# A change to a kernel

A Trainium2 kernel in Tile. Each change is traced through the code before it is run; then its result is given, and at the end why.

## The reference

~~~python
import numpy as np
def setup_inputs():
    batch, seq, hidden = 16, 512, 768
    return {
        "x": np.random.randn(batch, seq, hidden).astype(np.float32),
        "w_qkv": np.random.randn(hidden, 3 * hidden).astype(np.float32),
    }
def reference(x: np.ndarray, w_qkv: np.ndarray) -> np.ndarray:
    qkv = np.matmul(x, w_qkv)
    hidden = x.shape[-1]
    q = qkv[..., :hidden]
    k = qkv[..., hidden:2*hidden]
    v = qkv[..., 2*hidden:]
    return np.stack([q, k, v], axis=0).astype(np.float32)
import numpy as _np_drawn
_drawn = setup_inputs
def setup_inputs():
    _np_drawn.random.seed(16434884)
    return _drawn()
~~~

## The kernel

This version passes the check below.

~~~python
from contextlib import ExitStack
import concourse.bass as bass
import concourse.tile as tile
from concourse import mybir
from concourse.masks import make_identity
from concourse._compat import with_exitstack
@with_exitstack
def kernel_body(
    ctx: ExitStack,
    tc: tile.TileContext,
    x: bass.AP,
    w_qkv: bass.AP,
    out: bass.AP,
):
    nc = tc.nc
    P = 128
    G = 32
    B, T, H = x.shape
    M = B * T
    K = H
    N3 = w_qkv.shape[1]
    KT = K // P
    KH = KT // 2
    KC = K // 4
    NP = M // (2 * P)
    CB = 512
    REM = N3 - 4 * CB
    Q_OFF = (0, 2 * CB + REM)
    R_OFF = 2 * CB
    fp32 = mybir.dt.float32
    f32r = mybir.dt.float32r
    bf16 = mybir.dt.bfloat16
    ident = mybir.ActivationFunctionType.Identity
    add = mybir.AluOpType.add
    sub = mybir.AluOpType.subtract
    x_flat = x.rearrange("b t h -> (b t) h")
    out_flat = out.rearrange("s b t h -> s (b t) h")
    ctx.enter_context(tc.manual_schedule())
    w_pool = ctx.enter_context(tc.tile_pool(name="w", bufs=1))
    tq_pool = ctx.enter_context(tc.tile_pool(name="tq", bufs=2))
    bt_pool = ctx.enter_context(tc.tile_pool(name="bt", bufs=1))
    o_pool = ctx.enter_context(tc.tile_pool(name="o", bufs=5))
    st_pool = ctx.enter_context(tc.tile_pool(name="st", bufs=3))
    or_pool = ctx.enter_context(tc.tile_pool(name="or", bufs=2))
    xin_pool = ctx.enter_context(tc.tile_pool(name="xin", bufs=3))
    xf_pool = ctx.enter_context(tc.tile_pool(name="xf", bufs=2))
    xb_pool = ctx.enter_context(tc.tile_pool(name="xb", bufs=4))
    rem_pool = ctx.enter_context(tc.tile_pool(name="rem", bufs=1))
    s_pool = ctx.enter_context(tc.tile_pool(name="s", bufs=2))
    ps_pool = ctx.enter_context(tc.tile_pool(name="ps", bufs=8, space=bass.MemoryType.PSUM))
    tiny = w_pool.tile([P, 1], fp32, name="tiny")
    eye = w_pool.tile([P, 176], bf16, name="eye")[:, :P]
    w_rem = [w_pool.tile([P, KH, REM], bf16, name="w_rem0"), None]
    b1 = [w_pool.tile([P, KT, CB], bf16, name=f"b1_{q}") for q in range(2)]
    b22 = [w_pool.tile([P, KH, CB], f32r, name=f"b22_{q}") for q in range(2)]
    t_0 = w_pool.tile([P, 4, KH, CB], f32r, name="t_0")
    w_rem[1] = rem_pool.tile([P, KH, REM], bf16, name="w_rem1")
    ts = [[t_0[:, n] for n in range(4)], None]
    both = bt_pool.tile([P, 2, KH * CB], fp32, name="both", tag="both")
    st_first = both[:, 0].rearrange("p (j n) -> p j n", j=KH)
    bt = both[:, 1].bitcast(bf16).rearrange("p (j n) -> p j n", j=KT)
    def load_w(dst, j0, nj, off, cols):
        rows = w_qkv.rearrange("(p j) n -> p j n", j=KT)
        nc.sync.dma_start(dst, rows[:, j0:j0 + nj, off:off + cols])
    stage = {}
    def load_blocks(q, c, nj=KH):
        if q == 0:
            t = tq_pool.tile([P, KT, CB], fp32, name="st0", tag="tq")
            for j in range(0, KT, nj):
                load_w(t[:, j:j + nj], j, nj, Q_OFF[q] + c * CB, CB)
            stage[q, 0, c], stage[q, 1, c] = t[:, :KH, :], t[:, KH:, :]
        else:
            for h in range(2):
                if c == 0 and h == 0:
                    t = st_first
                else:
                    t = st_pool.tile([P, KH, CB], fp32, name="st1", tag="st")[:]
                load_w(t, h * KH, KH, Q_OFF[q] + c * CB, CB)
                stage[q, h, c] = t
    def sum_w(q, n):
        t1, t2, t3, t4 = ts[q]
        o, in0, in1 = {
            1: (t1, stage[q, 0, 1], stage[q, 0, 0]),
            2: (t2, stage[q, 1, 1], t1),
            3: (t3, stage[q, 1, 1], stage[q, 0, 1]),
            4: (t4, stage[q, 1, 0], t2),
        }[n]
        nc.vector.tensor_tensor(o, in0, in1, op=sub)
    xin, xf, xb, sr = {}, {}, {}, {}
    def load_x_half(p, h, eng):
        rows = x_flat[p * 2 * P:(p + 1) * 2 * P, :].rearrange("(g b) k -> b g k", b=G)
        for i in (2 * h, 2 * h + 1):
            eng.dma_start(xin[p][i * G:(i + 1) * G], rows[:, :, i * KC:(i + 1) * KC])
    def load_x_rows(p, parts=range(8)):
        if p not in xin:
            xin[p] = xin_pool.tile([P, 2 * P // G, KC], fp32, name="xin")
        rows = x_flat[p * 2 * P:(p + 1) * 2 * P, :].rearrange("(g b) k -> b g k", b=G)
        for n in parts:
            r, i = divmod(n, 4)
            gs = slice(r * P // G, (r + 1) * P // G)
            nc.sync.dma_start(
                xin[p][i * G:(i + 1) * G, gs], rows[:, gs, i * KC:(i + 1) * KC]
            )
    def load_x(p, other):
        xin[p] = xin_pool.tile([P, 2 * P // G, KC], fp32, name="xin")
        load_x_half(p, 0, nc.sync)
        if other is not None:
            load_x_half(p, 1, other)
    def transpose(p, parts=1, which=None):
        if p not in xf:
            xf[p] = xf_pool.tile([P, KT, 2 * P], fp32, name="xf")
        turned = xf[p][:].rearrange("p j (g b) -> p g j b", b=G)
        rows = xin[p][:].rearrange("p g (a j) -> p g j a", a=G)
        n = 2 * P // G // parts
        for i in range(parts) if which is None else (which, ):
            g = i * n
            nc.vector.transpose(turned[:, g:g + n], rows[:, g:g + n])
    def load_rows(p):
        xin[p] = xin_pool.tile([P, 2, K], fp32, name="xin")
        rows = x_flat[p * 2 * P:(p + 1) * 2 * P, :]
        nc.sync.dma_start(xin[p][:], rows.rearrange("(r m) k -> m r k", m=P))
    xc, turned_rows = {}, {}
    def shared_cast(dst, src, n):
        nc.vector.tensor_copy(out=dst[:, :n], in_=src[:, :n])
        nc.scalar.activation(dst[:, n:], src[:, n:], ident)
    def cast_row(p, r, n):
        if p not in xc:
            xc[p] = s_pool.tile([P, 2, K], bf16, name="xc", tag="s")
        shared_cast(xc[p][:, r], xin[p][:, r], n)
    def turn_row(p, r):
        if r == 0:
            xb[p] = xb_pool.tile([P, KT, 2 * P], bf16, name="xb", tag="xb")
        cols = xc[p][:, r, :].rearrange("m (p j) -> m j p", j=KT)
        ps = ps_pool.tile([P, KT, P], bf16, name="ps")
        for j in range(KT):
            nc.tensor.transpose(ps[:, j, :], cols[:, j, :], eye)
        turned_rows[p, r] = ps
    def copy_row(p, r, h, eng):
        n = slice(h * KH, (h + 1) * KH)
        dst, src = xb[p][:, n, r * P:(r + 1) * P], turned_rows[p, r][:, n, :]
        if eng is nc.scalar:
            eng.activation(dst, src, ident)
        else:
            eng.tensor_copy(out=dst, in_=src)
    def round_x(p):
        xb[p] = xb_pool.tile([P, KT, 2 * P], bf16, name="xb", tag="xb")
        nc.gpsimd.tensor_copy(out=xb[p][:], in_=xf[p][:])
    act, dve = nc.scalar, nc.vector
    def round_row(p, r, eng):
        n = slice(r * P, (r + 1) * P)
        if r == 0:
            xb[p] = xb_pool.tile([P, KT, 2 * P], bf16, name="xb", tag="xb")
        if eng is act:
            eng.activation(xb[p][:, :, n], xf[p][:, :, n], ident)
        else:
            eng.tensor_copy(out=xb[p][:, :, n], in_=xf[p][:, :, n])
    def sums_x(p, eng=None):
        t = xf[p]
        a11, a12 = t[:, :KH, :P], t[:, KH:, :P]
        a21, a22 = t[:, :KH, P:], t[:, KH:, P:]
        s = s_pool.tile([P, 5, KH, P], f32r, name="s")
        sr[p] = s
        sums = {
            1: lambda g: g.tensor_tensor(s[:, 1], a21, a22, op=add),
            2: lambda g: g.tensor_tensor(s[:, 2], s[:, 1], a11, op=sub),
            3: lambda g: g.tensor_tensor(s[:, 3], a11, a21, op=sub),
            0: lambda g: g.tensor_copy(out=s[:, 0], in_=a22),
            4: lambda g: g.tensor_tensor(s[:, 4], a12, s[:, 2], op=sub),
        }
        if eng is not None:
            return sums
        for n in (1, 2, 3, 0, 4):
            sums[n](nc.gpsimd)
    class Quad:
        pass
    def quad(p, q, pool=o_pool, tag="o"):
        u = Quad()
        u.p, u.q = p, q
        u.o = pool.tile([P, 2, 2 * CB], fp32, name="o", tag=tag)
        u.x = u.y = u.z = None
        return u
    def product(u, n, ps, start):
        t1, t2, t3, t4 = ts[u.q]
        if n <= 2:
            h = (n - 1) * KH
            lhs = [xb[u.p][:, h + j, :P] for j in range(KH)]
            rhs = [b1[u.q][:, h + j, :] for j in range(KH)]
        else:
            k, t = {3: (4, b22[u.q][:]), 4: (0, t4), 5: (1, t1), 6: (2, t2), 7: (3, t3)}[n]
            lhs = [sr[u.p][:, k, j, :] for j in range(KH)]
            rhs = [t[:, j, :] for j in range(KH)]
        for j in range(KH):
            nc.tensor.matmul(
                ps[:], lhs[j], rhs[j],
                start=(start and j == 0), stop=(j == KH - 1), skip_group_check=True,
            )
    def bank():
        return ps_pool.tile([P, CB], fp32, name="ps")
    def evacuate(u):
        nc.scalar.activation(u.o[:, 0, :CB], u.x[:], ident)
    def do(u, n, out=True):
        c11, c12 = u.o[:, 0, :CB], u.o[:, 0, CB:]
        c21, c22 = u.o[:, 1, :CB], u.o[:, 1, CB:]
        if n == 1:
            u.x = bank()
            product(u, 1, u.x, True)
            if out:
                evacuate(u)
        elif n == 2:
            u.z = bank()
            product(u, 2, u.z, True)
            nc.vector.tensor_tensor(c11, c11, u.z[:], op=add)
        elif n == 6:
            first = u.x is None
            if first:
                u.x = bank()
            product(u, 6, u.x, first)
            nc.scalar.activation(c12, u.x[:], ident)
        elif n == 5:
            u.y = bank()
            product(u, 5, u.y, True)
            if u.p == NP - 1:
                nc.scalar.activation(c22, u.y[:], ident)
        elif n == 7:
            product(u, 7, u.x, False)
            if u.p == NP - 1:
                nc.vector.tensor_tensor(c22, c22, u.x[:], op=add)
            else:
                nc.scalar.activation(c22, u.x[:], ident)
                nc.vector.tensor_tensor(c22, c22, u.y[:], op=add)
        elif n == 4:
            product(u, 4, u.x, False)
            nc.scalar.activation(c21, u.x[:], ident)
        elif n == 3:
            product(u, 3, u.y, False)
            nc.vector.tensor_tensor(c12, c12, u.y[:], op=add)
    def rows_of(s, p, lo, hi):
        return out_flat[s, p * 2 * P:(p + 1) * 2 * P, lo:hi].rearrange("(r m) n -> m r n", m=P)
    def store_quad(u):
        if u.q == 0:
            nc.sync.dma_start(rows_of(0, u.p, 0, H), u.o[:, :, :H])
            nc.sync.dma_start(rows_of(1, u.p, 0, 2 * CB - H), u.o[:, :, H:])
        else:
            part = 2 * H - Q_OFF[1]
            nc.sync.dma_start(rows_of(1, u.p, H - part, H), u.o[:, :, :part])
            nc.sync.dma_start(rows_of(2, u.p, 0, H), u.o[:, :, part:])
    def rem_row(p, r, ps):
        for j in range(KT):
            nc.tensor.matmul(
                ps, xb[p][:, j, r * P:(r + 1) * P], w_rem[j // KH][:, j % KH, :],
                start=(j == 0), stop=(j == KT - 1), skip_group_check=True,
            )
    def rem(p, eng=nc.sync, between=None):
        ps = ps_pool.tile([P, 2, REM], fp32, name="ps")
        rem_row(p, 0, ps[:, 0, :])
        if between is not None:
            between()
        rem_row(p, 1, ps[:, 1, :])
        def copied():
            o = or_pool.tile([P, 2, REM], fp32, name="orem")
            act.activation(o[:], ps[:], ident)
            return lambda: eng.dma_start(rows_of(1, p, R_OFF - H, R_OFF - H + REM), o[:])
        return copied
    def two(a, b, early, u=None):
        do(a, 1)
        do(b, 1, u is None)
        if u is None:
            early()
            rem(a.p)()()
        else:
            middle(u)
            copied = rem(a.p, between=lambda: third(u))
            evacuate(b)
            early()
            copied()()
            fourth(u)
            load_x(a.p + 3, nc.sync)
        do(a, 2)
        do(b, 2)
        summed(a, b)
    def summed(a, b, between={}, store=True):
        parts = {7: (1, CB, 2 * CB), 4: (1, 0, CB), 3: (0, CB, 2 * CB)}
        for i, (u, n) in enumerate(
            ((a, 6), (b, 6), (a, 5), (a, 7), (b, 5), (b, 7), (a, 4), (a, 3), (b, 4), (b, 3))
        ):
            do(u, n)
            if store == "parts" and n in parts:
                store_cols(u, *parts[n], nc.sync)
            elif n == 3 and store:
                store_quad(u)
            between.get(i, lambda: None)()
    def add_first(u):
        c12, c21, c22 = u.o[:, 0, CB:], u.o[:, 1, :CB], u.o[:, 1, CB:]
        u.z = bank()
        product(u, 1, u.z, True)
        for c in (c22, c12, c21):
            dve.tensor_tensor(c, c, u.z[:], op=add)
    def add_second(u):
        product(u, 2, u.z, False)
        act.activation(u.o[:, 0, :CB], u.z[:], ident)
        store_quad(u)
    def plain(a, b, c, d, early, rem_c, stored=False):
        add_first(a)
        add_first(b)
        rem(a.p)()()
        do(c, 1)
        do(d, 1)
        early()
        rem_c()
        do(c, 2)
        do(d, 2)
        add_second(a)
        add_second(b)
        if stored:
            for u in (c, d):
                store_cols(u, 0, 0, CB, nc.sync)
    def store_cols(u, r, lo, hi, eng):
        c = Q_OFF[u.q] + lo
        n = hi - lo
        row = (2 * u.p + r) * P
        src = u.o[:, r, lo:hi]
        left = (c // H + 1) * H - c
        if left >= n:
            dst = out_flat[c // H, row:row + P, c % H:c % H + n]
        else:
            assert 2 * left == n
            first = out_flat[c // H, row:row + P, c % H:H]
            dst = bass.AP(first.tensor, first.offset, [[H, P], [M * H - H + left, 2], [1, left]])
            src = src.rearrange("m (s n) -> m s n", s=2)
        eng.dma_start(dst, src)
    def rem_stored(p, r):
        ps = bank()
        rem_row(p, r, ps[:, :REM])
        o = or_pool.tile([P, 2, REM], fp32, name="orem")
        half = REM // 2
        nc.scalar.activation(o[:, 0, :half], ps[:, :half], ident)
        nc.vector.tensor_copy(out=o[:, 0, half:], in_=ps[:, half:REM])
        row = (2 * p + r) * P
        nc.scalar.dma_start(out_flat[1, row:row + P, R_OFF - H:R_OFF - H + REM], o[:, 0, :])
    def last(a, b):
        do(a, 1)
        do(b, 1)
        rem_stored(a.p, 0)
        for u in (a, b):
            do(u, 2)
            store_cols(u, 0, 0, CB, nc.sync)
        do(a, 6)
        do(b, 6)
        for u in (a, b):
            do(u, 5)
            do(u, 7)
            store_cols(u, 1, CB, 2 * CB, nc.sync)
        for u in (a, b):
            do(u, 4)
            store_cols(u, 1, 0, CB, nc.scalar if u is a else nc.sync)
            do(u, 3)
            store_cols(u, 0, CB, 2 * CB, nc.sync)
        rem_stored(a.p, 1)
    ND = 2
    zero = xb_pool.tile([P, CB], bf16, name="zero", tag="xb")
    nc.vector.memset(zero[:], 0.0)
    load_rows(0)
    nc.scalar.activation(tiny[:], zero[:, :1], ident)
    make_identity(nc, eye)
    load_rows(1)
    load_blocks(0, 0, 1)
    load_blocks(0, 1)
    st_rem = o_pool.tile([P, KT, REM], fp32, name="str", tag="o")
    load_x_rows(2, (0, ))
    load_w(st_rem[:], 0, KT, R_OFF, REM)
    load_x_rows(2, range(1, 8))
    load_blocks(1, 0)
    def busy(n):
        ps = bank()
        for _ in range(n):
            nc.tensor.matmul(ps[:], zero[:, :P], zero[:], start=True, stop=True)
    def cast_j(q, c, w, j, eng=act):
        src = stage[q, j // KH, c][:, j % KH, :]
        if eng is act:
            eng.activation(w[:, j, :], src, ident)
        else:
            eng.tensor_copy(out=w[:, j, :], in_=src)
    quads = {}
    def block(q, c, w, groups, between={}):
        ps = {}
        late = []
        def finish(n):
            p, r = divmod(n, 2)
            u = quads[p, q]
            act.activation(u.o[:, r, c * CB:(c + 1) * CB], ps[n][:], ident)
        for i, (js, tiles) in enumerate(groups):
            for n in tiles:
                p, r = divmod(n, 2)
                if n not in ps:
                    ps[n] = bank()
                for j in js:
                    nc.tensor.matmul(
                        ps[n][:], xb[p][:, j, r * P:(r + 1) * P], w[:, j, :],
                        start=(j == 0), stop=(j == KT - 1), skip_group_check=True,
                    )
                if KT - 1 not in js:
                    continue
                if (p, q) not in quads:
                    quads[p, q] = quad(p, q)
                late.append(lambda n=n: finish(n))
            between.get(i, lambda: None)()
        return late
    def halves(tiles):
        return [(range(h * KH, (h + 1) * KH), tiles) for h in range(2)]
    def middle(u):
        do(u, 6)
        do(u, 5)
        act.activation(u.o[:, 1, CB:], u.y[:], ident)
    def third(u):
        c22 = u.o[:, 1, CB:]
        product(u, 7, u.x, False)
        dve.tensor_tensor(c22, c22, u.x[:], op=add)
        do(u, 3)
    def fourth(u):
        do(u, 4)
        store_quad(u)
    def ahead(p, reversed_pair):
        transpose(p)
        if reversed_pair:
            sums_x(p)
            round_x(p)
        else:
            round_x(p)
            sums_x(p)
    singles = [((0, ), (0, 1)), ((0, ), (2, 3))]
    singles += [((j, ), range(4)) for j in range(1, KT)]
    busy(10)
    for r in range(2):
        cast_row(0, r, K // 2)
    for r in range(2):
        turn_row(0, r)
        copy_row(0, r, 0, dve)
    busy(2)
    for r in range(2):
        cast_row(1, r, 480)
    for r in range(2):
        turn_row(1, r)
    shared_cast(b1[0][:, 0], stage[0, 0, 0][:, 0, :], 288)
    copy_row(1, 0, 0, dve)
    copy_row(1, 1, 0, act)
    cast_j(0, 0, b1[0], 1, dve)
    for p, r in ((0, 0), (0, 1), (1, 0), (1, 1)):
        copy_row(p, r, 1, act)
    for j in range(2, KT):
        cast_j(0, 0, b1[0], j, dve)
    late0 = block(0, 0, b1[0], singles)
    cast_j(0, 1, bt, 0, dve)
    cast_j(0, 1, bt, 1, act)
    cast_j(0, 1, bt, 2, dve)
    sum_w(0, 1)
    late0[0]()
    cast_j(0, 1, bt, 3, act)
    cast_j(0, 1, bt, 4, dve)
    cast_j(0, 1, bt, 5, act)
    sum_w(0, 2)
    for f in late0[1:]:
        f()
    dve.tensor_copy(out=w_rem[0][:], in_=st_rem[:, :KH])
    nc.gpsimd.tensor_copy(out=w_rem[1][:], in_=st_rem[:, KH:])
    nc.gpsimd.tensor_copy(out=b22[0][:], in_=stage[0, 1, 1])
    late = block(0, 1, bt, [((j, ), range(4)) for j in range(KT)])
    rems = [rem(p) for p in range(2)]
    transpose(2, 2)
    late[0]()
    late[1]()
    round_row(2, 0, act)
    rem_stores = [rems[0]()]
    late[2]()
    round_row(2, 1, act)
    sums = sums_x(2, dve)
    sums[0](nc.gpsimd)
    sums[1](dve)
    sums[2](dve)
    sum_w(0, 3)
    sums[3](dve)
    sums[4](dve)
    u = quad(2, 0)
    do(u, 1)
    late[3]()
    rem_stores.append(rems[1]())
    load_blocks(1, 1)
    for store in rem_stores:
        store()
    load_x_rows(3)
    for p in range(2):
        store_quad(quads[p, 0])
    load_x(4, nc.sync)
    do(u, 2)
    cast_j(1, 0, b1[1], 0)
    rem2 = rem(2)
    middle(u)
    cast_j(1, 0, b1[1], 1)
    store2 = []
    def rest():
        sum_w(0, 4)
        third(u)
        for j in range(2, KT):
            cast_j(1, 0, b1[1], j)
        for j in range(KH):
            cast_j(1, 1, bt, j)
        store2.append(rem2())
    def end():
        fourth(u)
        store2[0]()
        for j in range(KH, KT):
            cast_j(1, 1, bt, j)
    slices = [((j, ), range(4)) for j in range(KT)]
    late = block(1, 0, b1[1], slices, {0: rest, 3: end})
    t_1 = [tq_pool.tile([P, 2, KH, CB], f32r, name=f"t_1{n}", tag="tq") for n in range(2)]
    ts[1] = [t_1[n // 2][:, n % 2] for n in range(4)]
    for f in late:
        f()
    sum_w(1, 1)
    sum_w(1, 2)
    transpose(3, 2)
    round_row(3, 0, nc.gpsimd)
    nc.gpsimd.tensor_copy(out=b22[1][:], in_=stage[1, 1, 1])
    round_row(3, 1, act)
    sums_x(3)
    sum_w(1, 3)
    sum_w(1, 4)
    for f in block(1, 1, bt, halves(range(4))):
        f()
    for p in range(2):
        store_quad(quads[p, 1])
    u2 = quad(2, 1, bt_pool, "both")
    do(u2, 1)
    do(u2, 2)
    def load_next(p, other):
        if p < NP:
            load_x(p, other)
    def early():
        ahead(ND + 2, False)
        load_x(ND + 3, nc.sync)
    two(quad(ND + 1, 0), quad(ND + 1, 1), early, u2)
    def early():
        ahead(ND + 3, True)
        load_x(ND + 5, nc.sync)
    two(quad(ND + 2, 0), quad(ND + 2, 1), early)
    transpose(ND + 4, 2, 0)
    for p in range(ND + 3, NP - 1, 2):
        first = p == ND + 3
        def turned():
            transpose(p + 1, 2, 1)
            round_x(p + 1)
            sums_x(p + 1)
        def early():
            ahead(p + 2, p + 2 < NP - 1)
            load_next(p + 4, nc.scalar)
        if not first:
            turned()
        load_next(p + 3, nc.sync)
        a, b = quad(p, 0), quad(p, 1)
        summed(a, b, {5: turned} if first else {}, False)
        c, d = quad(p + 1, 0), quad(p + 1, 1)
        final = p + 3 >= NP
        plain(a, b, c, d, early, lambda: rem(c.p)()(), final)
        summed(c, d, {} if final else {0: lambda: transpose(p + 3, 2, 0)}, "parts" if final else True)
    last(quad(NP - 1, 0), quad(NP - 1, 1))
_INS = ['x', 'w_qkv']
_OUTS = [((3, 16, 512, 768), 'float32')]
def kernel(**inputs):
    import numpy as _np
    import concourse.bacc as _bacc
    import concourse.tile as _tile
    from concourse import mybir as _mybir
    from concourse.bass_utils import run_bass_kernel_spmd as _run
    nc = _bacc.Bacc("TRN2", target_bir_lowering=False, num_devices=1)
    arrays, args = {}, []
    for name in _INS:
        a = _np.ascontiguousarray(inputs[name])
        if a.dtype.kind in "iu":
            a = a.astype(_np.int64)
        arrays[f"in_{name}_dram"] = a
        args.append(nc.dram_tensor(f"in_{name}_dram", a.shape, _mybir.dt.from_np(a.dtype), kind="ExternalInput").ap())
    for i, (shape, dtype) in enumerate(_OUTS):
        dt = _mybir.dt.from_np(_np.dtype(dtype))
        args.append(nc.dram_tensor(f"out_{i}_dram", shape, dt, kind="ExternalOutput").ap())
    with _tile.TileContext(nc) as tc:
        kernel_body(tc, *args)
    r = _run(nc, [arrays], core_ids=[0])
    got = tuple(r.results[0][f"out_{i}_dram"] for i in range(len(_OUTS)))
    return got[0]
~~~

## The check

Each version is built for the chip and then run in the instruction-level simulator with its race detector on. The run must end, and the outputs must be finite and agree with the reference within bounds. A version can fail by a data race, a semaphore race, a deadlock, NaN or inf, wrong values, a read of memory that it has not written, or a refusal by the build. The simulator fills memory that was never written with NaN and refuses most reads of bytes that still belong to an earlier tile. Tile gives a tile its slot at its first write; tiles of one tag take their slots in the order in which the code first writes them, while other ready work may be reordered; a deadlock over slots is found when the kernel is built.

## Change 1, to the kernel above

~~~diff
--- before.py
+++ after.py
@@ -434,7 +434,7 @@
         cast_row(0, r, K // 2)
     for r in range(2):
         turn_row(0, r)
-        copy_row(0, r, 0, dve)
+        copy_row(0, r, 0, (dve, nc.gpsimd)[r])
     busy(2)
     for r in range(2):
         cast_row(1, r, 480)
~~~

### Trace

1. The diff has one hunk, in the start-up loop `for r in range(2): turn_row(0, r); copy_row(0, r, 0, ...)`. The fourth argument changes from `dve` to `(dve, nc.gpsimd)[r]`. For r = 0 the engine stays the Vector engine; for r = 1 it becomes GpSimd. The buffers touched are `turned_rows[0, 1]` (tag `ps`, a PSUM tile `[P, KT, P]` bf16) as source and `xb[0][:, 0:3, 128:256]` (tag `xb`, SBUF) as destination. No shape, tag, index or semaphore is named by the edit.

2. Which instruction does the new argument produce? `copy_row` computes `n = slice(h * KH, (h + 1) * KH)`; with H = 768, KT = 6 and KH = 3, so h = 0 gives `slice(0, 3)`. The destination is `xb[0][:, 0:3, r * P:(r + 1) * P]`, and the source is `turned_rows[0, r][:, 0:3, :]`. The branch is `if eng is nc.scalar: eng.activation(...)`, `else: eng.tensor_copy(out=dst, in_=src)`. For r = 1, `eng` is `nc.gpsimd`, so the else branch issues `nc.gpsimd.tensor_copy(out=dst, in_=src)`.

3. Where does the source live? `turn_row` writes `ps = ps_pool.tile([P, KT, P], bf16, name="ps")` through `nc.tensor.transpose(ps[:, j, :], cols[:, j, :], eye)` and stores it with `turned_rows[p, r] = ps`. The pool is `tc.tile_pool(name="ps", bufs=8, space=bass.MemoryType.PSUM)`. Per partition the tile holds 6 × 128 × 2 = 1536 bytes, inside one 2048-byte bank. The operand `src` is therefore a PSUM operand, with no SBUF copy in between.

4. May GpSimd read it? The Trainium skill's page on PSUM says that GpSimd can reach PSUM neither for reading nor for writing, and that a GpSimd instruction with a PSUM operand is rejected by the compiler back end's verifier with "GPSIMD Instructions cannot access PSUM". The question is then whether something reroutes the copy. Engine choice is left to the scheduler only for `nc.any` operations; here the engine is named explicitly as `nc.gpsimd`, and the body also enters `tc.manual_schedule()`. No printed line moves the copy to another engine.

5. Is the branch really reached? The loop runs r = 0 and r = 1 at trace time in plain Python, with no condition around it. On the first trip the tuple selects `dve`; on the second and last trip index 1 selects `nc.gpsimd`. The instruction is emitted on every build, independent of data.

6. Do the other GpSimd copies contradict this? `nc.gpsimd.tensor_copy(out=w_rem[1][:], in_=st_rem[:, KH:])` reads `o_pool` SBUF. `nc.gpsimd.tensor_copy(out=b22[0][:], in_=stage[0, 1, 1])` reads `tq_pool` SBUF. `round_x` reads `xf[p]`, also SBUF, and `sums_x` works on `xf` and `s`, both SBUF. Each of these keeps away from PSUM, whereas the other PSUM readers (`evacuate`, `finish`, the other `copy_row` calls, `rem` and `rem_stored` among them) use the Scalar or Vector engine. The changed copy is the only GpSimd access to a `ps` tile.

7. Names and order: `dve` is bound by `act, dve = nc.scalar, nc.vector` above the loop, and `nc.gpsimd` exists, so Python raises no name error. `xb[0]` is allocated in `turn_row(0, 0)` before either copy, and the r = 1 columns 128:256 for j = 0..2 are still written before `block(0, 0, ...)` names them. The later `copy_row(0, 1, 1, act)` covers j = 3..5, disjoint from 0..2. The element count of 3 × 128 per partition matches on both sides, and both dtypes are bf16. Ordering between the GpSimd write and the matmul read would be supplied by the dependency tracking, so no race or stale read is suggested.

8. Slots: the `xb` and `ps` tags keep the same first writes in the same order, since `turn_row` does the allocation and TensorE the first write of `ps`. For `xb[0]` the first write is still the r = 0 copy on the Vector engine. Nothing here points to a slot cycle.

9. Weighing: the only fault found is a GpSimd read of a PSUM tile, emitted unconditionally, and it is met when the kernel is built, before any simulated instruction could race or give wrong values. Data flow, shapes and slots are otherwise intact. The forecast is a refusal by the build over the operand's memory for that engine.

Verdict before the run: the build refuses it (chance of passing: 2 in 100).

### Result

The version was refused by the build.

~~~text
ValueError: I-170 (InstTensorCopy): ins[0], tensor 'ps_163', is in PSUM, which the Pool engine (nc.gpsimd) cannot read or write, and the compiler refuses it. Issue this instruction on nc.vector or nc.scalar, or give it a tensor in SBUF
  line 585, in kernel: kernel_body(tc, *args)
  line 437, in kernel_body: copy_row(0, r, 0, (dve, nc.gpsimd)[r])
  line 144, in copy_row: eng.tensor_copy(out=dst, in_=src)
~~~

## Trying a fix

Steps 3 and 4 found this fault: tensor 'ps_163' is `turned_rows[0, 1]`, and I-170 is the `tensor_copy` that line 437 issues through line 144. To stay off Vector, as the change does, the r = 1 copy needs another engine that reads PSUM, which leaves `act`, chosen at the call.

~~~diff
--- before.py
+++ after.py
@@ -435,5 +435,5 @@
     for r in range(2):
         turn_row(0, r)
-        copy_row(0, r, 0, (dve, nc.gpsimd)[r])
+        copy_row(0, r, 0, (dve, act)[r])
     busy(2)
     for r in range(2):
~~~

The r = 1 copy becomes an `activation` with `ident`, the form that `copy_row(1, 1, 0, act)` already uses on such a tile. It waits only for `turn_row(0, 1)`, whose casts stand earlier on both engines, so no cycle of waits appears. It writes the same disjoint bytes of `xb[0]`, and the bank's readers are ordered by dependency tracking. Slots and first writes stay as they were. The remaining risk, a second hidden fault, looks small. Chance of passing: 96 in 100.

The patched version passed the check.

The run confirms that the build accepts the r = 1 copy on the Scalar engine and that the outputs agree; the patched version was not run on a chip. The patch cures the fault. It keeps the copy off the Vector engine but gives up GpSimd as its engine, and Scalar's share of `cast_row(1, r, 480)` now stands behind it in that engine's order.

## Why change 1 failed

The deciding rule is that GpSimd can neither read nor write PSUM; the message and the Trainium skill's PSUM page both state it. The destination in `xb[0]` is SBUF and plays no part. In the kernel before the change the same copy ran on `dve`, an engine that may read PSUM, so these lines met no such refusal.

On a chip. The build refuses this version, so no program exists and nothing reaches a chip.

The trace in hindsight. Steps 3 and 4 decided it, and both hold. The count 6 × 128 × 2 = 1536 bytes, within a 2048-byte bank, holds too. So does step 6's claim that this is the only GpSimd access to a `ps` tile. Steps 7 and 8, on ordering and slots with GpSimd as the writer of `xb[0]`, remain not run, because the refusal comes first; the patched version tests them only with the Scalar engine as the writer. No second fault showed once the engine was changed.

To carry over. When a change moves a copy to `nc.gpsimd`, follow both operands back to the pools that allocated them, through helper functions and dictionaries such as `turned_rows`; a PSUM tile on either side is refused by the build.
